# A change to a kernel

A Trainium2 kernel in Tile. Each change is traced through the code before it is run; then its result is given, and at the end why.

## The inputs

From the reference program:

~~~python
D_MODEL = 1024
BATCH = 1
SEQ = 2048
DEPTH = 1
ATTN_HEADS = 8
ATTN_KV_HEADS = 2
HEAD_DIM = 64
ATTN_GROUP = ATTN_HEADS // ATTN_KV_HEADS
ATTN_WIDTH = ATTN_HEADS * HEAD_DIM
KV_WIDTH = ATTN_KV_HEADS * HEAD_DIM
ROT_DIM = HEAD_DIM // 4
ROPE_THETA = 500000.0
IDX_HEADS = 4
IDX_DIM = 64
TOPK_MAX = 256
Q_BLOCK = 128
SSM_HEADS = 16
SSM_HEAD_DIM = 64
SSM_WIDTH = SSM_HEADS * SSM_HEAD_DIM
SSM_GROUPS = 4
SSM_HEADS_PER_GROUP = SSM_HEADS // SSM_GROUPS
SSM_STATE = 64
CONV_K = 4
CHUNK = 128
CONV_WIDTH = SSM_WIDTH + 2 * SSM_GROUPS * SSM_STATE
N_BRANCH = 2
EPS = 1e-6
SPLIT_SIZES = (ATTN_WIDTH, KV_WIDTH, KV_WIDTH, ATTN_WIDTH,
               IDX_HEADS * IDX_DIM, IDX_DIM, IDX_HEADS,
               SSM_WIDTH, SSM_WIDTH, SSM_GROUPS * SSM_STATE, SSM_GROUPS * SSM_STATE, SSM_HEADS,
               N_BRANCH * D_MODEL)
IN_WIDTH = sum(SPLIT_SIZES)
SPLIT_OFFSETS = tuple(int(o) for o in np.cumsum(SPLIT_SIZES)[:-1])
_drawn_inputs = setup_inputs
def setup_inputs(seed: int = 0) -> dict:
    key = jax.random.key(seed)
    ks = jax.random.split(key, 16)
    f32 = jnp.float32
    x = jax.random.normal(ks[0], (BATCH, SEQ, D_MODEL), f32)
    offset = jax.random.randint(ks[1], (BATCH, 1), 0, 4096, dtype=jnp.int32)
    positions = jnp.arange(SEQ, dtype=jnp.int32)[None, :] + offset
    norm_w = 1.0 + 0.02 * jax.random.normal(ks[2], (DEPTH, D_MODEL), f32)
    w_in = jax.random.normal(ks[3], (DEPTH, D_MODEL, IN_WIDTH), f32) * D_MODEL ** -0.5
    gate_bias = 0.01 * jax.random.normal(ks[4], (DEPTH, N_BRANCH * D_MODEL), f32)
    conv_w = jax.random.normal(ks[5], (DEPTH, CONV_K, CONV_WIDTH), f32) * CONV_K ** -0.5
    conv_b = 0.01 * jax.random.normal(ks[6], (DEPTH, CONV_WIDTH), f32)
    u = jax.random.uniform(ks[7], (DEPTH, SSM_HEADS), f32)
    dt0 = jnp.exp(u * (jnp.log(0.1) - jnp.log(0.001)) + jnp.log(0.001))
    dt_bias = dt0 + jnp.log(-jnp.expm1(-dt0))
    a_log = jnp.log(jax.random.uniform(ks[8], (DEPTH, SSM_HEADS), f32, 1.0, 16.0))
    d_skip = 1.0 + 0.1 * jax.random.normal(ks[9], (DEPTH, SSM_HEADS), f32)
    ssm_norm_w = 1.0 + 0.02 * jax.random.normal(ks[10], (DEPTH, SSM_WIDTH), f32)
    w_branch_a = jax.random.normal(ks[11], (DEPTH, ATTN_WIDTH, D_MODEL), f32) * ATTN_WIDTH ** -0.5
    w_branch_b = jax.random.normal(ks[12], (DEPTH, SSM_WIDTH, D_MODEL), f32) * SSM_WIDTH ** -0.5
    w_out = jax.random.normal(ks[13], (DEPTH, D_MODEL, D_MODEL), f32) * D_MODEL ** -0.5
    final_norm_w = 1.0 + 0.02 * jax.random.normal(ks[14], (D_MODEL,), f32)
    return {"x": x, "positions": positions, "norm_w": norm_w, "w_in": w_in, "gate_bias": gate_bias,
            "conv_w": conv_w, "conv_b": conv_b, "dt_bias": dt_bias, "a_log": a_log, "d_skip": d_skip,
            "ssm_norm_w": ssm_norm_w, "w_branch_a": w_branch_a, "w_branch_b": w_branch_b,
            "w_out": w_out, "final_norm_w": final_norm_w}
def setup_inputs(seed=0):
    import zlib
    import numpy as np
    out = dict(_drawn_inputs(seed))
    spreads = {}
    factors = {'norm_w': 3.604,
     'gate_bias': 27.472,
     'conv_b': 26.036,
     'ssm_norm_w': 94.564,
     'final_norm_w': 23.659,
     'd_skip': 27.241}
    for name, (base, spread) in spreads.items():
        noise = np.random.default_rng([zlib.crc32(name.encode()), seed]).standard_normal(out[name].shape)
        drawn = base * np.exp(spread * noise) if base else spread * noise
        out[name] = __import__('jax').numpy.asarray(drawn.astype(out[name].dtype))
    for name, factor in factors.items():
        out[name] = (out[name] * factor).astype(out[name].dtype)
    return out
~~~

## The kernel

This version passes the check below. Parts that the changes do not touch are left out, as marked.

~~~python
import math
from contextlib import ExitStack
import numpy as _np
import concourse.bass as bass
import concourse.tile as tile
from concourse import mybir
from concourse.masks import make_identity
FT = mybir.dt.float32
F16 = mybir.dt.float16
BF = mybir.dt.bfloat16
I32 = mybir.dt.int32
U8 = mybir.dt.uint8
# ... lines 13 to 16 left out
PSUM = bass.MemoryType.PSUM
DRAM = bass.MemoryType.DRAM
P = 128
S = 2048
D = 1024
NT = S // P
KC = D // P
H = 8
G = 2
HD = 64
IH = 4
NH = 16
SG = 4
TOPK = 256
EPS = 1e-6
C_Q, C_K, C_V, C_ZA, C_QI = 0, 512, 640, 768, 1280
# ... lines 33 to 38 stand in the diff
    for g in gens:
        yield from g
def _nothing():
    pass
def _run_all(gen):
    while True:
        try:
            next(gen)
        except StopIteration as e:
            return e.value
def _take(gen, n):
    for _ in range(n):
        try:
            yield next(gen)
        except StopIteration:
            return
def _pace(gen, t):
    while t > 0:
        try:
            w = next(gen)
        except StopIteration:
# ... lines 60 to 64 left out
def _zip(a, b, na, nb):
    ia = ib = 0
    la = lb = True
    while la or lb:
        if la and (not lb or ia * nb <= ib * na):
            try:
                w = next(a)
                ia += 1
                yield w
            except StopIteration:
                la = False
        elif lb:
            try:
                w = next(b)
                ib += 1
                yield w
            except StopIteration:
                lb = False
def interleave(main, sides):
    total = max(1e-9, main[1])
    done, pos = 0.0, [0.0] * len(sides)
    for w in main[0]:
        done += w
        for k, (gen, ln) in enumerate(sides):
            while pos[k] is not None and pos[k] < ln * done / total:
                try:
                    pos[k] += next(gen)
                except StopIteration:
                    pos[k] = None
    for k, (gen, ln) in enumerate(sides):
        if pos[k] is not None:
            for _ in gen:
                pass
T_MIN = 16.0
# ... lines 99 to 107 stand in the diff
    def pool(name, bufs, **kw):
        return ctx.enter_context(tc.tile_pool(name=name, bufs=bufs, **kw))
    x_d = a["x"][0]
    w_d = a["w_in"][0]
    cst = pool("cst", 1)
    dram = pool("dram", 1, space=DRAM)
    sm = pool("sm", 4)
    xctx = ExitStack()
    xp = xctx.enter_context(tc.tile_pool(name="xp", bufs=1))
    xsctx = ExitStack()
    xs = xsctx.enter_context(tc.tile_pool(name="xs", bufs=1))
    psc = ExitStack()
    psA = psc.enter_context(tc.tile_pool(name="psA", bufs=3, space=PSUM))
    psT = psc.enter_context(tc.tile_pool(name="psT", bufs=3, space=PSUM))
    psL = psc.enter_context(tc.tile_pool(name="psL", bufs=2, space=PSUM))
    def accps(shape, dt=FT):
# ... lines 124 to 157 left out
    wsc = cst.tile([P, 2 * 32], I32, name="wsc")
    wns = cst.tile([P, 32, KC], FT, name="wns")
    def pow2(f2, name):
        t = sm.tile([P, 1], I32, name=name + "t", tag="p2t")
# ... lines 162 to 164 left out
        V.tensor_scalar(t, f2.bitcast(I32), 23, None, OP.logical_shift_right)
# ... lines 166 to 172 left out
    def rsqrt(v, n, name, pool_):
# ... lines 174 to 176 left out
        yi = y.bitcast(I32)
        V.tensor_scalar(h, v, -0.5, None, OP.mult)
        V.tensor_scalar(yi, v.bitcast(I32), 1, None, OP.logical_shift_right)
        V.tensor_scalar(yi, yi, -1.0, float(0x5F3759DF), OP.mult, OP.add)
        for _ in range(3):
# ... lines 182 to 185 left out
    def weights_g(src, n, kc, fold, mxf, name, stage, wp, wtag, junk=None):
        st = stage.tile([P, kc, n], FT, name=name + "w", tag="st")
        o = 0
        for sr in (src if isinstance(src, list) else [src]):
            SP.dma_start(st[:, :, o:o + sr.shape[1]], sr.rearrange("(c p) n -> p c n", p=P))
# ... lines 191 to 196 left out
        A.activation(lo if junk is None else junk, st, AF.Square, accum_out=ac)
# ... lines 198 to 206 left out
        if fold is not None:
            ns = wns[:, len(used) - 1, :kc]
            V.tensor_scalar(ns, fold, s, None, OP.mult)
            sc = [ns[:, c:c + 1] for c in range(kc)]
        else:
            sc = [s] * kc
        for c in range(kc):
            PL.tensor_scalar(hi[:, c], st[:, c], sc[c], 0.0, OP.mult, OP.add)
            V.scalar_tensor_tensor(lo[:, c], st[:, c], sc[c], hi[:, c], OP.mult, OP.subtract)
            yield 0.45
        return hi, lo, s, inv
    def weights(*args):
        return _run_all(weights_g(*args))
    MARK("rope")
    cs = xp.tile([P, NT, 16], FT, name="cs")
    sn = xp.tile([P, NT, 16], FT, name="sn")
    with tc.tile_pool(name="pr", bufs=1) as pr:
        posi = pr.tile([P, NT], I32, name="posi")
        SP.dma_start(posi, a["positions"][0].rearrange("(i p) -> p i", p=P))
        posf = pr.tile([P, NT], FT, name="posf")
        V.tensor_copy(posf, posi)
        inv_freq = _np.float32(500000.0) ** (-_np.arange(0, 16, 2, dtype=_np.float32) / _np.float32(16))
        ang = pr.tile([P, NT, 8], FT, name="ang")
        for j in range(8):
            V.tensor_scalar(ang[:, :, j], posf, float(inv_freq[j]), None, OP.mult)
        kk = pr.tile([P, NT, 8], FT, name="kk")
# ... lines 233 to 235 left out
        for _ in range(4):
# ... lines 237 to 244 left out
        ab = pr.tile([P, NT, 8], FT, name="ab")
        V.scalar_tensor_tensor(ab, ang, -1.0, ang, OP.mult, OP.max)
        V.tensor_scalar(ab, ab, -1.0, math.pi / 2, OP.mult, OP.add)
        A.activation(cs[:, :, 0:8], ab, AF.Sin)
        V.tensor_copy(cs[:, :, 8:16], cs[:, :, 0:8])
    xh = xp.tile([P, KC, S], F16, name="xh")
    xl = xp.tile([P, KC, S], F16, name="xl")
    def xbatch(ts, p0):
        MARK("xT")
        n = len(ts)
        ss = p0.tile([P, n], FT, name="ssb")
        th = [p0.tile([P, D], F16, name="th") for _ in ts]
        for k in range(n):
            A.activation(th[k], xts[k], AF.Square, accum_out=ss[:, k:k + 1])
        V.tensor_scalar(ss, ss, 2.0 ** -20 / D, EPS * 2.0 ** -20, OP.mult, OP.add)
        rs = rsqrt(ss, n, "xb", p0)
        tl = [p0.tile([P, D], F16, name="tl") for _ in ts]
        for k, i in enumerate(ts):
# ... lines 263 to 272 left out
    def xtile(i, p0):
# ... lines 274 to 281 left out
        A.activation(th, xt, AF.Square, accum_out=ss)
# ... lines 283 to 298 left out
    def proj(ps, i, hi, lo, first=True, last=True):
        tk = slice(i * P, (i + 1) * P)
# ... lines 301 to 304 left out
    def rope(t, nh, i, pool_, k=1):
        r1 = pool_.tile([P, k, nh, 16], FT, name="r1", tag=f"r1_{nh}", bufs=1)
        r2 = pool_.tile([P, k, nh, 16], FT, name="r2", tag=f"r2_{nh}", bufs=1)
        c_, s_ = cs[:, i:i + k, None, :], sn[:, i:i + k, None, :]
# ... lines 309 to 321 left out
    dts = xs.tile([P, NT, NH], FT, name="dts")
    acm = xs.tile([P, NT, NH], FT, name="acm")
    fst = xs.tile([P, NT, NH], FT, name="fst")
    dec = xs.tile([P, NT, NH // 2], FT, name="dec")
    acr = dram.tile([NT * NH, P], FT, name="acr")
    ecr = dram.tile([NT * NH, P], FT, name="ecr")
    W = {}
    def dt_steps(b, pd):
        MARK("dt")
        while "dt" not in W:
# ... lines 332 to 334 left out
        bs = slice(4 * b, 4 * b + 4)
# ... lines 336 to 405 left out
    def projT(ps, b, hi, lo, m):
        tk = slice(b * 512, (b + 1) * 512)
        ms = slice(m * P, (m + 1) * P)
# ... lines 409 to 416 left out
    def load_bc(pr2, ws):
        MARK("ssdW")
        w = yield from weights_g([w_d[:, C_BB + 128 * pr2:C_BB + 128 * pr2 + 128], w_d[:, C_CB + 128 * pr2:C_CB + 128 * pr2 + 128]],
                                 256, KC, nw, mxn, f"bc{pr2}", ws, wpB, "w0")
        W["bc", pr2] = w[0], w[1], conv_scale(w[3], 8 + pr2, 2, 2, f"cwb{pr2}")
    def load_x(g, ws):
        MARK("ssdW")
        w = yield from weights_g(w_d[:, C_XB + 256 * g:C_XB + 256 * g + 256], 256, KC, nw, mxn, f"x{g}", ws, wpB, f"w{1 + 2 * (g % 2)}")
        W["x", g] = w[0], w[1], conv_scale(w[3], 2 * g, 2, 1, f"cwx{g}")
    def load_z(g, ws):
        MARK("ssdW")
        w = yield from weights_g(w_d[:, C_ZB + 256 * g:C_ZB + 256 * g + 256], 256, KC, nw, mxn, f"z{g}", ws, wpB, f"w{2 + 2 * (g % 2)}")
# ... lines 429 to 433 left out
    def load_i(c0, n, key, tag, ws):
        MARK("ssdW")
        hi, lo, _, _ = yield from weights_g(w_d[:, c0:c0 + n], n, KC, nw, mxn, key, ws, wpB, tag)
        W[key] = hi, lo
    def load_dt(ws, wp):
        MARK("dt")
        hi, lo, _, inv = yield from weights_g(w_d[:, C_DT:C_DT + NH], NH, KC, nw, mxn, "dt", ws, wp, "wd")
# ... lines 441 to 506 left out
    def scan(u):
# ... lines 508 to 511 left out
        st = Sbd[gl]
        if b == 0:
            V.memset(st, 0.0)
        ssq = sp.tile([P, 4], FT, name="ssq")
        hs = slice(4 * g, 4 * g + 4)
        gp = slice(gl * HD, (gl + 1) * HD)
        D_ = {}
        def stage_a(k):
            MARK("ssd")
            c = 4 * b + k
            tk = slice(k * P, (k + 1) * P)
# ... lines 523 to 527 left out
            PE.matmul(pcb, bt[gp, tk], dd[gp, gl, tk], start=True, stop=True)
# ... lines 529 to 543 left out
        def stage_c(k):
# ... lines 545 to 551 left out
            for j in range(2):
                PE.matmul(py[:, j], e0[:, j], st[:, j], start=False, stop=(j == 1))
            if c < NT - 1:
# ... lines 555 to 557 left out
                for j in range(2):
                    for hf in range(2):
                        r = slice(hf * 64, (hf + 1) * 64)
                        V.scalar_tensor_tensor(st[r, j, r], st[r, j, r], dec[r, c, 2 * g + j:2 * g + j + 1], pst[r, j, r], OP.mult, OP.add)
# ... lines 562 to 565 left out
            A.activation(sj, zu[:, k], AF.Square, accum_out=ssq[:, k:k + 1])
# ... lines 567 to 589 left out
        next(tl_, None)
        stage_a(0)
        yield 1
        for k in range(4):
            if k < 2:
                for _ in range(2):
                    if next(tl_, None) is not None:
                        yield 0.5
            else:
                next(tl_, None)
# ... lines 600 to 609 left out
    def need(key):
        while key not in W:
            next(wst[0], None)
    NI = IH * HD + HD + IH
    ictx = ExitStack()
    wpB = ictx.enter_context(tc.tile_pool(name="wpB", bufs=1))
    if True:
        with tc.tile_pool(name="p0", bufs=4) as p0, tc.tile_pool(name="wsS", bufs=2) as wsS:
            gb, gx = load_bc(0, wsS), load_x(0, wsS)
            next(gb)
# ... lines 620 to 623 left out
            next(gx)
            next(gb)
            xbatch(range(4), p0)
            _run_all(gb)
            _run_all(gx)
        ra_ = dict(reuse_waits="tile")
        with tc.tile_pool(name="cp", bufs=2, **ra_) as cp, tc.tile_pool(name="bcp", bufs=2, **ra_) as bcp, \
                tc.tile_pool(name="xzp", bufs=2, **ra_) as xzp, tc.tile_pool(name="sp", bufs=2, **ra_) as sp:
            ectx = ExitStack()
            wsB = ectx.enter_context(tc.tile_pool(name="wsB", bufs=1, **ra_))
            p0b = ectx.enter_context(tc.tile_pool(name="p0b", bufs=1, **ra_))
            pd = ectx.enter_context(tc.tile_pool(name="pd", bufs=1, **ra_))
            xt_ = lambda *ts: _chain(*(xtile(i, p0b) for i in ts))
            wst = [_chain(load_z(0, wsB), load_x(1, wsB), load_z(1, wsB))]
            def x_stream():
                yield from xt_(4, 5)
                yield from dt_steps(0, pd)
                for b in range(1, 4):
                    yield from xt_(*range(max(6, 4 * b), 4 * b + 4))
                    X.add(b)
                    yield from dt_steps(b, pd)
            xst = x_stream()
            for u in range(-1, 15):
# ... lines 647 to 650 left out
                else:
                    while ("dt", u // 2 % 4) not in W:
                        next(xst, None)
                    sides.append((scan(u), 11))
                while (u + 1) // 2 % 4 not in X:
                    next(xst, None)
                if u == 5:
                    wst[0] = _chain(load_bc(1, wsB), load_x(2, wsB), load_z(2, wsB), load_x(3, wsB), load_z(3, wsB))
                    next(wst[0], None)
# ... lines 660 to 663 left out
                if u == 14:
                    wst[0] = _chain(load_i(C_QI, 256, "iq", "w0", wsB), load_i(C_QI + 256, NI - 256, "ik", "w1", wsB))
                    sides.append((_pace(wst[0], tm), tm))
                    gz = projs(15)
                    interleave((_take(gz, 2), 10.2), sides)
                    need("ik")
                    interleave((gz, 10.4), [(scan(15), SC15)])
                else:
                    interleave((projs(u + 1), tm), sides)
            _run_all(TAIL.pop(0))
            ectx.close()
    psc.close()
    psA = psc.enter_context(tc.tile_pool(name="psA1", bufs=4, space=PSUM, reuse_waits="tile"))
    psT = psc.enter_context(tc.tile_pool(name="psT1", bufs=2, space=PSUM, reuse_waits="tile"))
    psL = psc.enter_context(tc.tile_pool(name="psL1", bufs=2, space=PSUM, reuse_waits="tile"))
    MARK("idx")
    kv = pool("kv", 1, side="right", reuse_waits="tile")
# ... lines 681 to 688 left out
    kctx = ExitStack()
    kx = kctx.enter_context(tc.tile_pool(name="kx", bufs=1, side="right", reuse_waits="tile"))
    p1 = ictx.enter_context(tc.tile_pool(name="p1", bufs=2, reuse_waits="tile"))
    kih = kx.tile([P, S], F16, name="kih")
    kil = kx.tile([P, S], F16, name="kil")
    wix = kx.tile([P, NT, IH], FT, name="wix")
    qix = dram.tile([NT, P, IH * P], F16, name="qix")
    if True:
        late = _nothing
        for i in range(NT):
# ... lines 699 to 712 left out
            def late(i=i, hl=hl):
# ... lines 714 to 716 left out
                qt = p1.tile([P, IH, P], F16, name="qt")
                A.copy(qt, pp[:, 0:4])
                V.tensor_copy(kih[:, i * P:(i + 1) * P], pp[:, 4])
                V.tensor_copy(kil[:, i * P:(i + 1) * P], pp[:, 5])
                SP.dma_start(qix[i], qt.rearrange("p h t -> p (h t)"))
        late()
    kihd, kild = dram.tile([P, S], F16, name="kihd"), dram.tile([P, S], F16, name="kild")
    wixd = dram.tile([P, NT, IH], FT, name="wixd")
# ... lines 725 to 729 left out
    xr_ = xctx.enter_context(tc.tile_pool(name="xr_", bufs=1, reuse_waits="tile"))
    ev = xctx.enter_context(tc.tile_pool(name="ev", bufs=2, reuse_waits="tile"))
    wpA = xctx.enter_context(tc.tile_pool(name="wpA", bufs=2, reuse_waits="tile"))
    wsA = xctx.enter_context(tc.tile_pool(name="wsA", bufs=1, reuse_waits="tile"))
    MARK("topk")
# ... lines 735 to 737 left out
    msk = dram.tile([NT, P, S], BF, name="msk")
    tie = junkp.tile([P, S], FT, name="tie")
    PL.iota(tie, pattern=[[1, S]], base=1, channel_multiplier=0, allow_small_or_imprecise_dtypes=True)
    V.tensor_scalar(tie, tie, -TINY, None, OP.mult)
    cbias = cst.tile([P, P], FT, name="cbias")
    V.memset(cbias, 0.0)
    PL.affine_select(cbias, cbias, pattern=[[-1, P]], compare_op=OP.is_ge, fill=-BIG, base=0, channel_multiplier=1)
    cmask = cst.tile([P, P], BF, name="cmask")
    V.memset(cmask, 0.0)
    PL.affine_select(cmask, cmask, pattern=[[-1, P]], compare_op=OP.is_ge, fill=-(2.0 ** 60), base=0, channel_multiplier=1)
    ysc = junkp.tile([P, S], FT, name="ysc")
    kz = cst.tile([P, 4, NT], FT, name="kz")
    SP.dma_start(kz, a["rank"])
    cneg = cst.tile([P, 1], FT, name="cneg")
    V.memset(cneg, -(2.0 ** 60))
    nsel = cst.tile([P, NT], FT, name="nsel")
# ... lines 754 to 769 stand in the diff
                ps = lgps([P, 512])
                PE.matmul(ps[:, :c1 - c0], qt[:, h], kih[:, c0:c1], start=True, stop=False)
                PE.matmul(ps[:, :c1 - c0], qt[:, h], kil[:, c0:c1], start=False, stop=True)
                r = lp.tile([P, 512], FT, name="r", tag="r")
                A.activation(r[:, :c1 - c0], ps[:, :c1 - c0], AF.Relu)
                V.scalar_tensor_tensor(sc[:, c0:c1], r[:, :c1 - c0], wix[:, i, h:h + 1],
                                       tie[:, c0:c1] if h == 0 else sc[:, c0:c1], OP.mult, OP.add,
                                       accum_out=s1[:, c0 // 512:c0 // 512 + 1] if h == IH - 1 else None)
                yield 0.6
    def causal(i, sc):
# ... lines 780 to 786 stand in the diff
        sct = {}
# ... lines 788 to 816 stand in the diff
        V.tensor_tensor(std, mean, mean, OP.mult)
        V.tensor_tensor(s2, s2, rn, OP.mult)
        V.tensor_tensor(s2, s2, std, OP.subtract)
        V.tensor_scalar(s2, s2, 1e-30, None, OP.max)
# ... lines 821 to 827 stand in the diff
        V.tensor_tensor(SS[:, 2], kz[:, 1, ts], cs[:, 0], OP.mult)
        V.tensor_scalar(SS[:, 3:4], cs, -252.5, None, OP.mult)
        V.tensor_copy(SS[:, 5:6], SS[:, 3:4])
        V.tensor_tensor(zz[:, 0], std[:, 0], kz[:, 0, ts], OP.mult)
        V.tensor_tensor(zz, zz, mean, OP.add)
        lo, hi, fl, fh = (SS[:, k:k + 1] for k in range(4))
        thr = XX[:, 0:1]
        def bc_(t, k):
            return t.to_broadcast([P, k, ng])
# ... lines 837 to 844 stand in the diff
                V.reciprocal(t1, t1)
                V.tensor_tensor(t2, t2, fl, OP.mult)
                V.tensor_tensor(t1, t1, t2, OP.mult)
                V.tensor_tensor(XX[:, 0:2], bc_(t1, 2), bc_(lo, 2), OP.add)
            else:
                if ps_ == "M":
                    V.tensor_tensor(t1, lo, zz, OP.max)
                else:
                    V.tensor_scalar(t1, lo, TINY if ps_ == "P" else -2049 * TINY, None, OP.max)
# ... lines 854 to 869 stand in the diff
            V.copy_predicated(SS, MM, XX)
            MMp = None if ps_ == "N" else MM
        V.reciprocal(cs, cs)
        cand = lp.tile([P, ng, 9], FT, name="cand", tag="cand")
        V.tensor_copy(cand[:, :, 0], hi[:, 0])
        for k, i in enumerate(tiles):
# ... lines 876 to 882 stand in the diff
        oh = lp.tile([P, ng, 9], FT, name="oh", tag="oh")
        V.tensor_tensor(oh, kz[:, 2, None, 0:9].to_broadcast([P, ng, 9]), t1[:, 0, :, None].to_broadcast([P, ng, 9]), OP.is_equal)
        V.tensor_reduce(t2[:, 0], oh, axis=AX.X, op=OP.add)
        V.tensor_tensor(oh, oh, cand, OP.mult)
        V.tensor_reduce(t1[:, 0], oh, axis=AX.X, op=OP.add)
        V.tensor_scalar(t2, t2, 1e38, -1e38, OP.mult, OP.add)
        V.tensor_tensor(t1, t1, t2, OP.add)
        for k, i in enumerate(tiles):
# ... lines 891 to 906 stand in the diff
    gd = dram.tile([NT, P, 2 * D], FT, name="gd")
    KHt = [kv.tile([P, S], F16, name=f"KH{g}") for g in range(G)]
    K2t = [kv.tile([P, S], F16, name=f"K2{g}") for g in range(G)]
    Vt = kv.tile([P, NT, G, 130], F16, name="Vt")
    V.memset(Vt, 1.0)
    jkS = xr_.tile([P, KC, 256], I8, name="jkS")
    def sect(c0, n, name):
        return weights_g(w_d[:, c0:c0 + n], n, KC, nw, mxn, name, wsA, wpA, "w", jkS)
    class gates:
        def __init__(self, k):
            self.k = k
        def prep(self):
            k = self.k
            self.hi, self.lo, _, inv_g = yield from sect(C_GT + 256 * k, 256, f"gt{k}")
            self.gi = cst.tile([P, 1], FT, name=f"gi{k}")
            V.tensor_scalar(self.gi, inv_g, 2.0 ** -10, None, OP.mult)
            self.gb = ev.tile([P, 256], FT, name="gb", bufs=1)
            SP.dma_start(self.gb, a["gate_bias"][:, 256 * k:256 * k + 256].to_broadcast([P, 256]))
        def tile(self, i, ps):
            k = self.k
            t = ev.tile([P, 2, 256], FT, name="gt", bufs=3)
            V.scalar_tensor_tensor(t, ps, self.gi, self.gb[:, None, :].to_broadcast([P, 2, 256]), OP.mult, OP.add)
            A.activation(t, t, AF.Tanh, scale=0.5)
            SP.dma_start(gd[i:i + 2, :, 256 * k:256 * k + 256].rearrange("i p n -> p i n"), t)
    class silu_a:
        def __init__(self, k):
            self.k = k
        def prep(self):
            k = self.k
            self.hi, self.lo, _, inv = yield from sect(C_ZA + 256 * k, 256, f"za{k}")
            self.z = cst.tile([P, 1], FT, name=f"zi{k}")
            V.tensor_scalar(self.z, inv, 2.0 ** -11, None, OP.mult)
        def tile(self, i, ps):
            k = self.k
            t = ev.tile([P, 2, 256], FT, name="zt2", tag="gt", bufs=3)
            A.activation(t, ps, AF.Tanh, scale=self.z)
            V.scalar_tensor_tensor(t, t, 1.0, ps, OP.add, OP.mult)
            SP.dma_start(zd[i:i + 2, :, 256 * k:256 * k + 256].rearrange("i p n -> p i n"), t)
    class keys:
        def prep(self):
            self.hi, self.lo, _, self.inv = yield from sect(C_K, 256, "kv")
# ... lines 948 to 951 left out
        def tile(self, i, ps):
            t = ev.tile([P, 2, 4, HD], FT, name="kvt", tag="gt", bufs=3)
            A.activation(t, ps.rearrange("p i (h d) -> p i h d", d=HD), AF.Copy, scale=2.0 ** -15)
            rope(t[:, :, 0:2], 2, i, ev, 2)
            ks = self.kst[0]
            for hf in range(2):
                V.tensor_copy(ks[:, :, :, 0, hf * 64:hf * 64 + 64], t[:, :, 0:2])
            V.tensor_tensor(ks[:, :, :, 1, 0:64], t[:, :, 0:2], ks[:, :, :, 0, 0:64], OP.subtract)
            V.tensor_copy(Vt[:, i:i + 2, :, 0:64], t[:, :, 2:4])
            V.tensor_tensor(Vt[:, i:i + 2, :, 65:129], t[:, :, 2:4], Vt[:, i:i + 2, :, 0:64], OP.subtract)
            def late():
                pp = trps([P, G, 2, 2, P], F16)
                for g in range(G):
                    for j in range(2):
                        for k in range(2):
                            PE.transpose(pp[:, g, j, k], ks[:, k, g, j], id16)
                    V.tensor_copy(KHt[g][:, i * P:(i + 2) * P].rearrange("p (k t) -> p k t", k=2), pp[:, g, 0])
                    A.copy(K2t[g][:, i * P:(i + 2) * P].rearrange("p (k t) -> p k t", k=2), pp[:, g, 1])
            return late
    class queries:
        def __init__(self, k):
            self.k = k
        def prep(self):
            k = self.k
            self.hi, self.lo, _, inv_q = yield from sect(C_Q + 256 * k, 256, f"q{k}")
# ... lines 977 to 979 left out
        def tile(self, i, ps):
            k = self.k
            t = ev.tile([P, 2, 4, HD], FT, name="qt2", tag="gt", bufs=3)
            A.activation(t, ps.rearrange("p i (h d) -> p i h d", d=HD), AF.Copy, scale=2.0 ** -15)
            rope(t, 4, i, ev, 2)
            SP.dma_start(qd[i:i + 2, :, 256 * k:256 * k + 256].rearrange("i p n -> p i n"), t.rearrange("p i h d -> p i (h d)"))
    def project(secs):
        preps = [sec.prep() for sec in secs]
        for _ in preps[0]:
            pass
        late = _nothing
        for k, sec in enumerate(secs):
            nxt = preps[k + 1] if k + 1 < len(secs) else iter(())
            if k == 0:
                next(nxt)
                next(nxt)
            for i in range(0, NT, 2):
                MARK("sect")
                ps = accps([P, 2, 256])
                for h in range(2):
# ... lines 1000 to 1003 left out
                    if i + h < 10:
                        next(nxt, None)
                    if i + h in (9, 13) and k + 2 < len(secs):
                        next(preps[k + 2])
                    yield 2.6
        late()
    qsc = []
    kvs = keys()
    zas = [silu_a(k) for k in range(2)]
    secs = [gates(k) for k in range(8)] + zas + [kvs] + [queries(k) for k in range(2)]
    ptk = project(secs)
    interleave((_take(ptk, NTK), NTK * 2.6), [(topk_stream(), TK)])
    def prep(src, kc, fold_, mxf, name, dst, n0, wsF, od=None):
        acs = sm.tile([P, 2], FT, name=name + "a", tag="wac2")
        sts = []
        for q_ in range(2):
            st = wsF.tile([P, kc, 256], FT, name=f"{name}{q_}w", tag="st")
            SP.dma_start(st, src[:, n0 + 256 * q_:n0 + 256 * q_ + 256].rearrange("(c p) n -> p c n", p=P))
            sts.append(st)
        yield 1
        for q_ in range(2):
# ... lines 1025 to 1030 stand in the diff
            V.tensor_tensor(ac, ac, mxf, OP.mult)
        pf = trps([P, 1])
        PE.matmul(pf, ones, ac, start=True, stop=True)
        f2 = sm.tile([P, 1], FT, name=name + "f", tag="wf2")
        V.tensor_copy(f2, pf)
        s, inv = pow2(f2, name)
        if fold_ is not None:
            ns = wns[:, len(used) - 1, :kc]
            V.tensor_scalar(ns, fold_, s, None, OP.mult)
            sc = [ns[:, c:c + 1] for c in range(kc)]
        else:
            sc = [s] * kc
        for q_ in range(2):
            cs_ = slice(n0 + 256 * q_, n0 + 256 * q_ + 256)
            d = dst
            if od is not None:
                d = [wsF.tile([P, kc, 256], F16, name=f"wod{k}", bufs=1) for k in range(2)]
                cs_ = slice(0, 256)
            for c in range(kc):
                PL.tensor_scalar(d[0][:, c, cs_], sts[q_][:, c], sc[c], 0.0, OP.mult, OP.add)
                V.scalar_tensor_tensor(d[1][:, c, cs_], sts[q_][:, c], sc[c], d[0][:, c, cs_], OP.mult, OP.subtract)
                yield 1
            if od is not None:
                for k in range(2):
                    SP.dma_start(od[:, k, :, n0 + 256 * q_:n0 + 256 * q_ + 256], d[k])
# ... lines 1056 to 1061 stand in the diff
        V.tensor_tensor(mzf, zas[0].z, zas[1].z, OP.max)
        V.tensor_tensor(mzf, mzf, mzf, OP.mult)
        for nh in range(2):
            _, inv_pa = yield from prep(a["w_branch_a"][0], 4, zf, mzf, f"pa{nh}", wpa, 512 * nh, wsF)
            s_pb, inv_pb = yield from prep(a["w_branch_b"][0], KC, snw, mxs, f"pb{nh}", wpb, 512 * nh, wsF)
            t = cst.tile([P, 1], FT, name=f"ra{nh}")
            V.tensor_scalar(t, inv_pa, s_pb, 2.0 ** 16, OP.mult, OP.mult)
            V.tensor_scalar(t, t, kvs.inv, None, OP.mult)
            ra.append(t)
            V.tensor_scalar(fold[:, 4 * nh:4 * nh + 4], inv_pb.to_broadcast([P, 4]), 2.0 ** -12, None, OP.mult)
        V.tensor_tensor(mfo, fold[:, 0:1], fold[:, 4:5], OP.max)
        V.tensor_tensor(mfo, mfo, mfo, OP.mult)
    od = dram.tile([P, 2, KC, D], F16, name="od")
    def output_weights(wsF):
        for nh in range(2):
            _, inv_o = yield from prep(a["w_out"][0], KC, fold, mfo, f"wo{nh}_", None, 512 * nh, wsF, od)
            io.append(inv_o)
    kctx.close()
    wb = pool("wb", 1, side="right", reuse_waits="tile")
    fold = wb.tile([P, KC], FT, name="fold")
    mfo = wb.tile([P, 1], FT, name="mfo")
    zf = wb.tile([P, 4], FT, name="zf")
# ... lines 1084 to 1090 stand in the diff
    V.tensor_reduce(nb, ne, axis=AX.X, op=OP.add)
    pn = trps([P, 1])
    PE.matmul(pn, ones, nb, start=True, stop=True)
    V.tensor_scalar(bad, pn, 0.5, None, OP.is_gt)
    xctx.close()
    MARK("wfin")
    psc.close()
    psL = pool("psL2", 3, space=PSUM, reuse_waits="tile")
    psO = pool("psO", 2, space=PSUM, reuse_waits="tile")
    psT = pool("psT2", 1, space=PSUM, reuse_waits="tile")
    psF = pool("psF", 2, space=PSUM, reuse_waits="tile")
    wf = pool("wf", 1, reuse_waits="tile")
    fi = at = pw = None
    def lgps2(shape):
        return psL.tile(shape, FT, name="lg2", tag="lg2")
    def trps2(shape, dt=FT):
        return psT.tile(shape, dt, name="tr2", tag="tr2")
    def fips(shape):
        return psF.tile(shape, FT, name="fi2", tag="fi2")
    wout = [wf.tile([P, KC, D], F16, name=f"wo{k}") for k in range(2)]
    fnw = wf.tile([P, D], FT, name="fnw")
    def rowscale(src, n, name, pool_):
        am = pool_.tile([P, 1], FT, name=name + "m", tag="rsm")
        V.tensor_reduce(am, src, axis=AX.X, op=OP.max, apply_absolute_value=True)
        t = pool_.tile([P, 1], I32, name=name + "t", tag="rs1")
        s = pool_.tile([P, 1], I32, name=name + "s", tag=name + "s")
        v = pool_.tile([P, 1], I32, name=name + "v", tag=name + "v")
        V.tensor_scalar(t, am.bitcast(I32), 23, None, OP.logical_shift_right)
# ... lines 1119 to 1124 left out
    def split_T(src, s, dst, nb, pool_):
        for hl in range(2):
            t = pool_.tile([P, nb * P], F16, name="sp", tag=f"sp{hl}_{nb}", bufs=1)
# ... lines 1128 to 1189 left out
    def att_B(i):
# ... lines 1191 to 1198 left out
        def pv():
            g, j, ph, pl = pend.pop(0)
            if j == 0:
                po[g] = [psO.tile([P, 2, 256], FT, name="po", tag="po") for _ in range(2)]
# ... lines 1203 to 1217 left out
        for g, j in steps:
            MARK("attB")
            js = slice(j * P, (j + 1) * P)
            hs = slice(4 * g, 4 * g + 4)
# ... lines 1222 to 1238 left out
        while pend:
# ... lines 1240 to 1246 left out
        yield from split_T(oaf, s_a, oT, 4, at)
        oTs[i] = (oT, va)
    def fin_M(i, fi):
        rows = slice(i * P, (i + 1) * P)
# ... lines 1251 to 1256 left out
        for nh in range(2):
            cs_ = slice(512 * nh, 512 * nh + 512)
# ... lines 1259 to 1282 left out
        yield from split_T(mg, s_m, mT, KC, fi)
        st_[-1 - i] = (mT, v_m)
    def fin_O(i, fi):
        rows = slice(i * P, (i + 1) * P)
# ... lines 1287 to 1290 left out
        for nh in range(2):
            cs_ = slice(512 * nh, 512 * nh + 512)
# ... lines 1293 to 1303 left out
        s1 = fi.tile([P, 1], FT, name="s1")
        sq = fi.tile([P, D], BF, name="sq", bufs=1)
        A.activation(sq, xr, AF.Square, accum_out=s1)
        V.tensor_scalar(s1, s1, 1.0 / D, EPS, OP.mult, OP.add)
        rs = rsqrt(s1, 1, "fr", fi)
# ... lines 1309 to 1314 left out
    def fin_stream():
        for i in range(NT):
            while i not in oTs:
                yield None
            mg_ = fin_M(i, fi)
            if i == 0:
                yield from mg_
            else:
                yield from _zip(mg_, fin_O(i - 1, fi), 24, 16)
        yield from fin_O(NT - 1, fi)
    def attention(first):
        nonlocal fi, at, pw
        with tc.tile_pool(name="fi", bufs=2, reuse_waits="tile") as fi, tc.tile_pool(name="at", bufs=2, reuse_waits="tile") as at, \
                tc.tile_pool(name="pw", bufs=3, reuse_waits="tile") as pw:
            fs = fin_stream()
            wt = [max(tB(i), T_MIN) for i in range(NT)]
            rate = (NT - 1) * T_FIN / sum(wt)
            for _ in att_A(0):
                pass
            for i in range(NT):
                sides = [(_pace(fs, rate * wt[i]), rate * wt[i])]
                if i + 1 < NT:
                    sides.append((att_A(i + 1), tA(i + 1)))
                interleave((att_B(i), tB(i)), sides)
# ... lines 1339 to 1343 left out
            for _ in fs:
                pass
    attention(True)
    def exact_topk(gp):
        nonlocal kih, kil, wix, tie, lgps
        lgps = lgps2
        kih = gp.tile([P, S], F16, name="kih2", bufs=1)
        kil = gp.tile([P, S], F16, name="kil2", bufs=1)
        wix = gp.tile([P, NT, IH], FT, name="wix2", bufs=1)
        tie = gp.tile([P, S], FT, name="tie2", bufs=1)
        SP.dma_start(kih, kihd)
        SP.dma_start(kil, kild)
        SP.dma_start(wix, wixd)
        PL.iota(tie, pattern=[[1, S]], base=1, channel_multiplier=0, allow_small_or_imprecise_dtypes=True)
        V.tensor_scalar(tie, tie, -TINY, None, OP.mult)
        left = gp.tile([P, S], FT, name="left", bufs=1)
        PL.iota(left, pattern=[[-1, S]], base=S, channel_multiplier=0, allow_small_or_imprecise_dtypes=True)
        qts.clear()
        for i in range(2, NT):
            n = (i + 1) * P
            x = gp.tile([P, S], FT, name="xsc", tag="xsc", bufs=1)
# ... lines 1365 to 1371 stand in the diff
            V.memset(u, 0)
            V.memset(m, -2147483648)
            for b in range(31, -1, -1):
                bit = (1 << b) if b < 31 else -2147483648
                V.tensor_scalar(cand, u, bit, None, OP.bitwise_or)
                V.tensor_tensor(thr, cand, m, OP.bitwise_xor)
                V.tensor_scalar(jk[:, :n], x[:, :n], thr.bitcast(FT), 0.0, OP.is_ge, OP.add, accum_out=cnt)
                V.tensor_scalar(ge, cnt, 256.0, None, OP.is_ge)
                V.scalar_tensor_tensor(u, ge, b, u, OP.logical_shift_left, OP.bitwise_or)
                if b == 31:
                    V.tensor_scalar(m, u, 31, 0x7FFFFFFF, OP.arith_shift_right, OP.bitwise_xor)
                    V.tensor_scalar(m, m, -2147483648, None, OP.bitwise_or)
            V.tensor_tensor(thr, u, m, OP.bitwise_xor)
            T = thr.bitcast(FT)
            V.tensor_scalar(jk[:, :n], x[:, :n], T, 0.0, OP.is_gt, OP.add, accum_out=cnt)
            V.tensor_scalar(nd, cnt, -1.0, 256.0, OP.mult, OP.add)
            V.scalar_tensor_tensor(y[:, :n], x[:, :n], T, left[:, :n], OP.is_equal, OP.mult)
            V.memset(t, 0.0)
            for b in range(11, -1, -1):
                V.tensor_scalar(t, t, 2.0 ** b, None, OP.add)
                V.tensor_scalar(jk[:, :n], y[:, :n], t, 0.0, OP.is_ge, OP.add, accum_out=cnt)
                V.tensor_tensor(cnt, cnt, nd, OP.is_lt)
                V.scalar_tensor_tensor(t, cnt, -(2.0 ** b), t, OP.mult, OP.add)
            V.tensor_scalar(y[:, :n], y[:, :n], t, -(2.0 ** 60), OP.is_lt, OP.mult)
            mk = gp.tile([P, S], BF, name="mk2", tag="mk2", bufs=1)
            V.scalar_tensor_tensor(mk[:, :n], x[:, :n], T, y[:, :n], OP.is_le, OP.mult)
            SP.dma_start(msk[i, :, :n], mk[:, :n])
    with tc.If(nc.values_load(bad[0:1, 0:1], min_val=0, max_val=1) > 0):
        with tc.tile_pool(name="gp", bufs=2) as gp:
            exact_topk(gp)
        attention(False)
    if dbg is not None:
        dbg.update(locals())
def _rank():
# ... lines 1406 to 1414 stand in the diff
        "ssm_norm_w", "w_branch_a", "w_branch_b", "w_out", "final_norm_w"]
def kernel(**inputs):
    import concourse.bacc as _bacc
    from concourse.bass_utils import run_bass_kernel_spmd as _run
    nc = _bacc.Bacc("TRN2", target_bir_lowering=False, num_devices=1)
    arrays, aps = {}, {}
    for name in _INS:
        v = _np.ascontiguousarray(inputs[name])
        arrays["in_" + name] = v
        aps[name] = nc.dram_tensor("in_" + name, v.shape, mybir.dt.from_np(v.dtype), kind="ExternalInput").ap()
    for name, f in CONSTS.items():
        v = f()
        arrays["in_" + name] = v
        aps[name] = nc.dram_tensor("in_" + name, v.shape, FT, kind="ExternalInput").ap()
    o = nc.dram_tensor("out_x", (S, D), FT, kind="ExternalOutput").ap()
    with tile.TileContext(nc) as tc:
# ... lines 1431 to 1433 left out
    return r.results[0]["out_x"].reshape(1, S, D)
~~~

## The check

Each version is built for the chip and then run in the instruction-level simulator with its race detector on. The run must end, and the outputs must be finite and agree with the reference within bounds. A version can fail by a data race, a semaphore race, a deadlock, NaN or inf, wrong values, a read of memory that it has not written, or a refusal by the build. The simulator fills memory that was never written with NaN and refuses most reads of bytes that still belong to an earlier tile. Tile gives a tile its slot at its first write; tiles of one tag take their slots in the order in which the code first writes them, while other ready work may be reordered; a deadlock over slots is found when the kernel is built.

## Change 1, to the kernel above

~~~diff
--- before.py
+++ after.py
@@ -33,6 +33,9 @@
 C_ZB, C_XB, C_BB, C_CB, C_DT, C_GT = 1604, 2628, 3652, 3908, 4164, 4180
 TINY = 2.0 ** -126
 BIG = 3.0e38
+LANES = [[([15, 6], [15]), ([13, 7], [13]), ([11, 9], [11])],
+         [([14, 5], [14]), ([12, 8], [12]), ([10, 4, 3, 2], [10])]]
+ORDER = [0, 1] + [i for lane in LANES for tiles, _ in lane for i in tiles]
 def MARK(label):
     pass
 def _chain(*gens):
@@ -99,9 +102,11 @@
 SC15 = 8.5
 TK = 360.0
 NTK = 160
-DVE0 = 1000.0
-T_OPS = 1.5
+LAG0 = 12
+LAGB = 6
+LANE1 = 20
 T_CNT = 4.0
+F_FIN = 1.5
 def hybrid_block(ctx, tc, a, out, dbg=None):
     nc = tc.nc
     V, A, PL, PE, SP = nc.vector, nc.scalar, nc.gpsimd, nc.tensor, nc.sync
@@ -754,16 +759,16 @@
     V.memset(nsel, 0.0)
     bad = cst.tile([P, 1], I32, name="bad")
     qts = {}
-    def load_q(i, lp):
+    def load_q(i, lp, ln):
         if i not in qts:
-            qts[i] = lp.tile([P, IH, P], F16, name="qs", tag="qs")
+            qts[i] = lp.tile([P, IH, P], F16, name="qs", tag=f"qs{ln}")
             SP.dma_start(qts[i].rearrange("p h t -> p (h t)"), qix[i])
         return qts[i]
-    def scores(i, sc, lp, s1):
+    def scores(i, sc, lp, s1, nxt=NT, ln=0):
         n = (i + 1) * P
-        qt = load_q(i, lp)
-        if i + 1 < NT:
-            load_q(i + 1, lp)
+        qt = load_q(i, lp, ln)
+        if nxt < NT:
+            load_q(nxt, lp, ln)
         for c0 in range(0, n, 512):
             c1 = min(n, c0 + 512)
             for h in range(IH):
@@ -780,7 +785,7 @@
         n = (i + 1) * P
         V.tensor_tensor(sc[:, n - P:n], sc[:, n - P:n], cbias, OP.add)
     NPASS = "PNM" + 10 * "L"
-    def topk_group(tiles, scp, lp):
+    def topk_group(tiles, onA, after, ln, scp, lp):
         ng = len(tiles)
         def st(name, w=1, dt=FT, **kw):
             return lp.tile([P, w, ng], dt, name=name, tag=name, **kw)
@@ -788,29 +793,22 @@
         s1 = lp.tile([P, ng, 4], FT, name="s1", tag="s1")
         s2 = st("s2")
         V.memset(s1, 0.0)
-        sca = scp.tile([P, 46 * P], FT, name="sca", tag="sca")
+        sca = scp.tile([P, 23 * P], FT, name="sca", tag="sca")
         off = 0
         for k, i in enumerate(tiles):
             sct[i] = sca[:, off:off + (i + 1) * P]
             off += (i + 1) * P
-            yield from scores(i, sct[i], lp, s1[:, k])
+            yield from scores(i, sct[i], lp, s1[:, k], tiles[k + 1] if k + 1 < ng else after, ln)
             MARK("topk")
             A.activation(jkA[:, :(i + 1) * P], sct[i], AF.Square, accum_out=s2[:, 0, k:k + 1])
             causal(i, sct[i])
-        load = [DVE0, 0.0]
-        onA = {}
-        for i in sorted(tiles, reverse=True):
-            n = (i + 1) * P
-            e = 0 if load[0] + n / 0.96 + 150 <= load[1] + n / 1.2 + 330 else 1
-            load[e] += (n / 0.96 + 150) if e == 0 else (n / 1.2 + 330)
-            onA[i] = e == 1
         rn, cs, cf, cg = st("rn"), st("cs"), st("cf"), st("cg")
         for k, i in enumerate(tiles):
             n = (i + 1) * P
             V.memset(rn[:, 0, k:k + 1], 1.0 / n)
-            V.memset(cs[:, 0, k:k + 1], 2.0 if onA[i] else 1.0)
-            V.memset(cf[:, 0, k:k + 1], n - (505.0 if onA[i] else 252.5))
-            V.memset(cg[:, 0, k:k + 1], n - (513.0 if onA[i] else 256.5))
+            V.memset(cs[:, 0, k:k + 1], 2.0 if i in onA else 1.0)
+            V.memset(cf[:, 0, k:k + 1], n - (505.0 if i in onA else 252.5))
+            V.memset(cg[:, 0, k:k + 1], n - (513.0 if i in onA else 256.5))
         mean, std, zz = st("mean"), st("std"), st("zz")
         V.tensor_reduce(mean[:, 0], s1, axis=AX.X, op=OP.add)
         V.tensor_tensor(mean, mean, rn, OP.mult)
@@ -821,7 +819,7 @@
         rs = rsqrt(s2[:, 0], ng, "tk", lp)
         V.tensor_tensor(std[:, 0], rs, s2[:, 0], OP.mult)
         SS, XX = st("SS", 6), st("XX", 6)
-        ts = slice(tiles[0], tiles[-1] + 1)
+        ts = slice(ORDER.index(tiles[0]), ORDER.index(tiles[0]) + ng)
         V.memset(SS, 0.0)
         V.scalar_tensor_tensor(SS[:, 0:1], std, -12.0, mean, OP.mult, OP.add)
         V.scalar_tensor_tensor(SS[:, 1:2], std, 7.0, mean, OP.mult, OP.add)
@@ -837,8 +835,6 @@
         MMp = None
         cnt, t1, t2, hf = st("cnt"), st("t1"), st("t2"), st("hf", 2)
         for ps_ in NPASS:
-            yield T_OPS
-            MARK("topk")
             if ps_ == "L":
                 V.scalar_tensor_tensor(t1, fh, 0.0, fl, OP.min, OP.subtract, reverse1=True)
                 V.tensor_tensor(t2, hi, lo, OP.subtract)
@@ -854,16 +850,16 @@
                 V.tensor_tensor(XX[:, 0:2], bc_(t1, 2), bc_(hi, 2), OP.min)
             for k, i in enumerate(tiles):
                 n = (i + 1) * P
-                if onA[i]:
+                if i in onA:
                     A.activation(jkA[:, :n], sct[i], AF.Sign, bias=thr[:, 0, k:k + 1], scale=-1.0, accum_out=cnt[:, 0, k:k + 1])
                 else:
                     V.tensor_scalar(jkV[:, :n], sct[i], thr[:, 0, k:k + 1], 0.0, OP.is_lt, OP.add, accum_out=cnt[:, 0, k:k + 1])
             if MMp is not None:
                 PL.tensor_scalar(hf, MMp[:, 0:2], 0.5, 0.5, OP.mult, OP.add)
                 PL.tensor_tensor(SS[:, 2:4], SS[:, 2:4], hf, OP.mult)
-            yield T_CNT
+            yield T_CNT * sum(i + 1 for i in tiles) / 22
             MARK("topk")
-            MM = st("MM", 6, I32)
+            MM = st("MM", 6, I32, bufs=4)
             V.tensor_tensor(MM[:, 0:6:2], bc_(cnt, 3), bc_(cg, 3), OP.is_lt)
             V.tensor_tensor(MM[:, 1:6:2], bc_(cnt, 3), bc_(cg, 3), OP.is_ge)
             V.tensor_tensor(XX[:, 2:6], bc_(cf, 4), bc_(cnt, 4), OP.subtract)
@@ -876,7 +872,7 @@
             n = (i + 1) * P
             V.scalar_tensor_tensor(ysc[:, :n], sct[i], hi[:, 0, k:k + 1], sct[i], OP.is_ge, OP.subtract, reverse1=True)
             V.max(cand[:, k, 1:9], ysc[:, :n])
-            yield 2.2 * n / 960
+            yield F_FIN * 2.2 * n / 960
             MARK("topk")
         V.tensor_tensor(t1, SS[:, 5:6], cs, OP.mult)
         V.tensor_scalar(t1, t1, -1.0, 3.5, OP.mult, OP.add)
@@ -891,16 +887,28 @@
             n = (i + 1) * P
             mk = ysc.bitcast(BF)[:, k % 3 * S:(k % 3 + 1) * S] if k % 3 < 2 else lp.tile([P, S], BF, name="mk", tag="mk", bufs=1)
             V.scalar_tensor_tensor(mk[:, :n], sct[i], t1[:, 0, k:k + 1], cneg.to_broadcast([P, n]), OP.is_lt, OP.mult,
-                                   accum_out=nsel[:, i:i + 1])
+                                   accum_out=nsel[:, ts.start + k:ts.start + k + 1])
             SP.dma_start(msk[i, :, :n], mk[:, :n])
-            yield 1.1 * n / 960
+            yield F_FIN * 1.1 * n / 960
             MARK("topk")
     scp = kctx.enter_context(tc.tile_pool(name="scp", bufs=1, side="right"))
     lp = kctx.enter_context(tc.tile_pool(name="lp", bufs=2, side="right"))
+    def topk_lane(ln):
+        for _ in range(LANE1 * ln):
+            yield 1.0
+        gr = LANES[ln]
+        for k, (tiles, onA) in enumerate(gr):
+            yield from topk_group(tiles, onA, gr[k + 1][0][0] if k + 1 < len(gr) else NT, ln, scp, lp)
     def topk_stream():
-        for lo_, hi_ in ((2, 9), (9, 13), (13, 16)):
-            yield from topk_group(list(range(lo_, hi_)), scp, lp)
-            yield 8.0
+        done, gens = [0.0, 0.0], [topk_lane(0), topk_lane(1)]
+        while gens[0] or gens[1]:
+            k = 0 if gens[0] and (not gens[1] or done[0] <= done[1]) else 1
+            try:
+                w = next(gens[k])
+                done[k] += w
+                yield w / 2
+            except StopIteration:
+                gens[k] = None
     MARK("sect")
     qd = dram.tile([NT, P, H * HD], FT, name="qd")
     zd = dram.tile([NT, P, H * HD], FT, name="zd")
@@ -1025,6 +1033,8 @@
             jk = dst[1][:, :, n0 + 256 * q_:n0 + 256 * q_ + 256] if od is None else wsF.tile([P, kc, 256], F16, name="wod0", bufs=1)
             A.activation(jk, sts[q_], AF.Square, accum_out=acs[:, q_:q_ + 1])
             yield 1
+        for _ in range(LAGB):
+            yield 1
         ac = sm.tile([P, 1], FT, name=name + "b", tag="wac")
         V.tensor_tensor(ac, acs[:, 0:1], acs[:, 1:2], OP.add)
         if mxf is not None:
@@ -1056,6 +1066,8 @@
         return s, inv
     ra, io = [], []
     def branch_weights(wsF):
+        for _ in range(LAG0):
+            yield 1
         for k in range(2):
             V.tensor_copy(zf[:, 2 * k:2 * k + 2], zas[k].z.to_broadcast([P, 2]))
         mzf = wb.tile([P, 1], FT, name="mzf")
@@ -1084,7 +1096,7 @@
     wpa = [wb.tile([P, 4, D], F16, name=f"wpa{k}") for k in range(2)]
     wpb = [wb.tile([P, KC, D], F16, name=f"wpb{k}") for k in range(2)]
     with tc.tile_pool(name="wsF", bufs=2, side="right", reuse_waits="tile") as wsF:
-        interleave((ptk, (208 - NTK) * 2.6), [(_chain(branch_weights(wsF), output_weights(wsF)), 110)])
+        interleave((ptk, (208 - NTK) * 2.6), [(_chain(branch_weights(wsF), output_weights(wsF)), 98 + LAG0 + 6 * LAGB)])
     ne = sm.tile([P, NT], FT, name="ne")
     V.tensor_tensor(ne, nsel, kz[:, 3], OP.not_equal)
     nb = sm.tile([P, 1], FT, name="nb")
@@ -1365,7 +1377,7 @@
             y = gp.tile([P, S], FT, name="ysc2", tag="ysc2", bufs=1)
             jk = gp.tile([P, S], U8, name="jk2", tag="jk2", bufs=1)
             s1 = gp.tile([P, 4], FT, name="s12", tag="s12")
-            _run_all(scores(i, x, gp, s1))
+            _run_all(scores(i, x, gp, s1, i + 1))
             causal(i, x)
             u, m, cand, thr, ge = (gp.tile([P, 1], I32, name=nm, tag=nm) for nm in ("u", "m", "cand", "thr", "ge"))
             cnt, nd, t = (gp.tile([P, 1], FT, name=nm, tag=nm) for nm in ("cnt2", "nd", "t2_"))
@@ -1406,9 +1418,9 @@
     from statistics import NormalDist
     n = _np.arange(1, S + 1)
     z = [NormalDist().inv_cdf(1 - min(max((TOPK - 3.5) / k, 1e-3), 0.999)) for k in n]
-    r = _np.stack([_np.array(z), n - (TOPK - 3.5)]).reshape(2, NT, P).transpose(2, 0, 1)
+    r = _np.stack([_np.array(z), n - (TOPK - 3.5)]).reshape(2, NT, P).transpose(2, 0, 1)[:, :, ORDER]
     k = _np.arange(NT, dtype=_np.float64)
-    c = _np.broadcast_to(_np.stack([k, -(2.0 ** 60) * _np.maximum((k + 1) * P - TOPK, 0)]), (P, 2, NT))
+    c = _np.broadcast_to(_np.stack([k, -(2.0 ** 60) * _np.maximum((_np.array(ORDER) + 1) * P - TOPK, 0)]), (P, 2, NT))
     return _np.ascontiguousarray(_np.concatenate([r, c], 1), dtype=_np.float32)
 CONSTS = {"rank": _rank}
 _INS = ["x", "positions", "norm_w", "w_in", "gate_bias", "conv_w", "conv_b", "dt_bias", "a_log", "d_skip",
~~~

### Trace

1. Hunks in order.
 - Constants: adds `LANES` (six groups of tiles in two lanes) and `ORDER` (16 tile indices).
 - Pacing: `DVE0`/`T_OPS` go; `LAG0`, `LAGB`, `LANE1`, `F_FIN` come.
 - `load_q`/`scores`: tag `qs` becomes `qs{ln}` and the prefetch takes `nxt`.
 - `topk_group`: new arguments; `sca` shrinks from 46*P to 23*P columns, tag `sca`; `onA` becomes a list.
 - `ts`: now a slice of `ORDER` positions.
 - Passes: one yield removed, the other scaled, and tag `MM` gets `bufs=4`.
 - Finish: yields scaled and the `nsel` column is now `ts.start + k`.
 - `topk_lane`/`topk_stream`: two generators merged by accumulated weight.
 - `prep`/`branch_weights`: idle yields; the interleave length changes.
 - `exact_topk` passes `i + 1`; `_rank` permutes its columns by `ORDER`.

2. `ORDER` and the constants. Flattened: [0, 1, 15, 6, 13, 7, 11, 9, 14, 5, 12, 8, 10, 4, 3, 2], which is 16 distinct indices. Group [15, 6] gets `slice(2, 4)`, [14, 5] gets 8:10, and [10, 4, 3, 2] gets 12:16. `r[:, :, ORDER]` permutes the rank rows alike. `c` row 1 uses `(ORDER + 1) * P - TOPK`, clipped at 0: the first two columns give 0, matching the memset `nsel`. Row 0 stays `k`, as `kz[:, 2, None, 0:9]` needs. The later `not_equal` compares like with like.

3. Does each group fit 23*P? In blocks: 16+7=23, 14+8=22, 12+10=22, 15+6=21, 13+9=22, 11+5+4+3=23. All fit, so there is no out-of-bounds write.

4. Query loads. In lane 0, tile 15 loads 15 and prefetches 6; tile 6 prefetches `after` = 13; then 13 finds itself in `qts`. The last tile of a lane gets `NT`, hence no load. With two slots per `qs{ln}`, loading 13 follows the last use of 15. The split tags keep the lanes apart here. `exact_topk` clears `qts` and walks 2..15 with `i + 1` and `ln=0`, as before.

5. How do the lanes overlap? `topk_stream` picks lane 0 while `done[0] <= done[1]`. Lane 1 first yields 1.0 twenty times. Lane 0's group [15, 6] scores: tile 15 has 2048 columns, 4 chunks * 4 heads * 0.6 = 9.6; tile 6 has 896 columns, 2 chunks, 4.8. Total 14.4. Each pass then yields 4.0*23/22 = 4.18, and there are 13 passes ("PNM" plus ten "L"), so the passes end near 68.8. The finish adds 1.5*3.3*2944/960, about 15, so the group ends near 84. Lane 1 starts at 20. Its first `scores` instructions are therefore traced inside lane 0's passes, with more than sixty units of lane 0's group still to come.

6. Question: where does lane 1's `sca` live? The line is `sca = scp.tile([P, 23 * P], FT, name="sca", tag="sca")`. The pool is `scp = kctx.enter_context(tc.tile_pool(name="scp", bufs=1, side="right"))`. The tag has no `ln` and there is no `bufs` override, so both lanes share a single slot. Lane 0's [15, 6] tile takes it at its first `V.scalar_tensor_tensor(sc[:, c0:c1], ...)`. It is released only after the last accessor, the mask line `V.scalar_tensor_tensor(mk[:, :n], sct[i], ...)` for tile 6 at about 84. Lane 1's [14, 5] tile is first written at about 20 and must wait for that release.

7. Could the scheduler run lane 0 to its end first, leaving lane 1's blocked write aside? Ready work may be reordered, so lane 0's later passes could go ahead unless something orders them behind lane 1. The shared tag `MM` does. Each pass makes a new tile with `MM = st("MM", 6, I32, bufs=4)`, and tiles of one tag are first written in code order.
 - Lane 0 writes `MM` number k at about 14.4 + 4.18k: number 5 at 35.3, number 6 at 39.5, number 13 at 68.8.
 - Lane 1 ends its scores at 20 + 9.6 + 4.8 = 34.4. One pass of 4.0*21/22 = 3.82 puts its first `MM` at about 38.2.
 - So lane 1's first `MM` comes in code order before lane 0's number 6.

8. Follow the circle. Lane 1's `MM` is written from `cnt`, which counts over `sct[14]` and `sct[5]` in lane 1's `sca`. That `sca` waits for release of lane 0's. Release needs lane 0's mask, which needs `t1`, `hi` and `SS` after all 13 passes, thus `MM` numbers 6 to 13. These must follow lane 1's first `MM`. The circle is closed whatever the priorities are. Extra free `MM` slots do not help, since order within the tag, not the count, blocks it. Exact weights do not matter either: lane 1's first `MM` would have to come after lane 0's thirteenth, a gap of thirty units.

9. Is `sca` possibly freed sooner? Every pass reads `sct[i]` in the Sign activation or the `is_lt` count; `ysc` and `mk` read it again. No earlier release exists.

10. Other shared tags: `s1`, `s2`, `SS`, `XX`, `cnt`, `cand` and `oh` have two slots in `lp`, one for each live group. The lanes' groups take roughly equal weight, so they alternate. `jkA`, `jkV` and `ysc` are shared single tiles, but their uses are ordered by tracked dependencies. Space: the `qs` split adds 2 KiB per partition and `sca` gives back 11.5 KiB, so no overflow follows from these. The `MM` tiles are tiny.

11. `LAG0`, `LAGB` and the length 98 + 12 + 36 = 146 only move where instructions are traced. `zas[k].z` is still read inside `branch_weights`, later than before.

12. Weighing: indices, bounds and constants hold. The one fault is that two concurrently live score buffers share one slot while `MM` order ties lane 0's progress to lane 1. It does not depend on timing in the run, and the build's slot allocation meets it before any value is computed. The forecast is a deadlock found at build.

Verdict before the run: it deadlocks (chance of passing: 4 in 100).

### Result

The version deadlocked.

~~~text
DeadlockException: Deadlock detected!
Tile cs_12894 (needed by I-12898, InstMemset from kernel.py::809) is waiting for a slot of tag 'cs' (without tag= or offset=, a tile's tag is its name) of pool 'lp' (bufs=2); all of that tag's slots are held by cs_11000, cs_11513.
Tile cf_12895 (needed by I-12899, InstMemset from kernel.py::810) is waiting for a slot of tag 'cf' (without tag= or offset=, a tile's tag is its name) of pool 'lp' (bufs=2); all of that tag's slots are held by cf_11001, cf_11514.
Tile cg_12896 (needed by I-12900, InstMemset from kernel.py::811) is waiting for a slot of tag 'cg' (without tag= or offset=, a tile's tag is its name) of pool 'lp' (bufs=2); all of that tag's slots are held by cg_11002, cg_11515.
Tile SS_12930 (needed by I-12932, InstMemset from kernel.py::823) is waiting for a slot of tag 'SS' (without tag= or offset=, a tile's tag is its name) of pool 'lp' (bufs=2); all of that tag's slots are held by SS_11036, SS_11549.
Tile qs_11392 (needed by I-11393, InstDMACopy from kernel.py::765) is waiting for a slot of tag 'qs1' of pool 'lp' (bufs=2); all of that tag's slots are held by qs_11158, qs_11160.
Tile qs_12799 (needed by I-12800, InstDMACopy from kernel.py::765) is waiting for a slot of tag 'qs0' of pool 'lp' (bufs=2); all of that tag's slots are held by qs_10890, qs_12535.
Tile s1_12879 (needed by I-12881, InstMemset from kernel.py::795) is waiting for a slot of tag 's1' (without tag= or offset=, a tile's tag is its name) of pool 'lp' (bufs=2); all of that tag's slots are held by s1_11154, s1_12531.
Tile rn_13403 (needed by I-13407, InstMemset from kernel.py::808) is waiting for a slot of tag 'rn' (without tag= or offset=, a tile's tag is its name) of pool 'lp' (bufs=2); all of that tag's slots are held by rn_11512, rn_12893.
[cut]
~~~

## Trying a fix

Step 6, with the circle of step 8, found it: cs_11000, traced before cs_11513, stays held, as [15, 6] cannot finish its passes. The cut message prints no 'sca' line. The repair must supply one score buffer per lane; the `tag="sca"` line does this while keeping both lanes.

~~~diff
--- before.py
+++ after.py
@@ -794,5 +794,5 @@
         s2 = st("s2")
         V.memset(s1, 0.0)
-        sca = scp.tile([P, 23 * P], FT, name="sca", tag="sca")
+        sca = scp.tile([P, 23 * P], FT, name="sca", tag=f"sca{ln}")
         off = 0
         for k, i in enumerate(tiles):
~~~

Lane 1 can write its scores while lane 0 still counts, so no `MM` waits on a later one. Two buffers of 23*P columns equal the old 46*P, so the right side grows at most by the extra `qs` slots, 2 KiB. Two slots of `cs`, `SS` and the like match two live groups. The remaining risks are a space limit in left-out lines or a hidden value fault; both look small. Chance of passing: 88 in 100.

The patched version passed the check.

The run confirms that the lane tag cures the fault for the check; nothing ran on a chip. It adds no order and gives up no part of the change: the two lanes, their pacing and `MM` with `bufs=4` stay. The space forecast held: two buffers of 23*P columns fit. No other tag had to change. The pass does not show which shared tile closed the circle.

## Why change 1 failed

Tiles of one tag share that tag's slots, and a waiting first write goes ahead only when a holder's last use is done. The check's description gives the order of first writes within a tag; `scp` with `bufs=1` gives the one slot. Before the change, `topk_stream` ran its groups one after another, so the next group's scores were traced only after the holder's masks.

On a chip. The build stops while the instructions are being ordered, so no program exists and nothing reaches a chip.

The trace in hindsight. The forecast was right, and steps 6 to 8 decided it; the run of the patched version bears out the shared slot. Step 10 names `jkA` as a shared single tile ordered by tracked dependencies, but misses that this order ties the lanes too: lane 1's Square of tile 14 into `jkA` is traced at about 29.6, before lane 0's fifth-pass Sign into `jkA` at about 31.1, and it reads lane 1's waiting `sca`. `MM` is therefore not the only link that can close the circle, and its role stays likely. The result settles that the slots given to the `lp` tags suffice, since the patched version leaves them unchanged.

To carry over. When a sequential stream of groups becomes interleaved lanes, count for every tag how many tiles are live at once against its `bufs`, then check whether another shared tag, a shared scratch tile or any other dependency forces the slot's holder to wait for the lane that wants the slot.
